# A change to a kernel

A Trainium2 kernel in raw Bass. Each change is traced through the code before it is run; then its result is given, and at the end why.

## The inputs

From the reference program:

~~~python
D_MODEL = 1024
BATCH = 1
SEQ = 512
DEPTH = 2
GRID_W = 64
CTX_LEN = 256
N_BRANCH = 4
BRANCH_W = D_MODEL // 2
GDN_HEADS = 4
GDN_DK = BRANCH_W // GDN_HEADS
GDN_DV = BRANCH_W // GDN_HEADS
GDN_CONV = 4
GDN_CHUNK = 64
HY_W = BRANCH_W
HY_ORDER = 2
HY_CONV = 3
HY_EMB = 33
HY_BANDS = (HY_EMB - 1) // 2
HY_FH = 64
HY_DECAY_TARGET = 1e-2
HY_FAST_PCT = 0.3
HY_SLOW_PCT = 1.5
HY_MIN_DECAY = math.log(HY_DECAY_TARGET) / HY_SLOW_PCT
HY_MAX_DECAY = math.log(HY_DECAY_TARGET) / HY_FAST_PCT
GQA_HEADS = 4
GQA_KV = 2
GQA_HD = BRANCH_W // GQA_HEADS
DIFF_HEADS = 4
DIFF_HD = BRANCH_W // DIFF_HEADS
DIFF_QK = DIFF_HD // 2
Q_BLOCK = 128
ROPE_THETA = 10000.0
EPS = 1e-6
ALPHA = (2.0 * DEPTH) ** 0.25
BETA = (8.0 * DEPTH) ** -0.25
N_IN = (3 * GDN_HEADS * GDN_DK + 4 * GDN_HEADS + BRANCH_W + 4 * HY_W + 2 * GQA_HEADS * GQA_HD + 2 * GQA_KV * GQA_HD
        + 4 * DIFF_HEADS * DIFF_QK + DIFF_HEADS * DIFF_HD + BRANCH_W + N_BRANCH * D_MODEL)
F32 = jnp.float32
~~~

The reference program's inputs, by name, type and shape:

~~~text
x: float32 [1, 512, 1024]
c: float32 [1, 1024]
ctx: float32 [1, 256, 1024]
c_ctx: float32 [1024]
w_ada: float32 [2, 1024, 3072]
b_ada: float32 [2, 3072]
w_in: float32 [2, 1024, 11792]
gdn_conv: float32 [2, 4, 1536]
gdn_a_log: float32 [2, 2, 4]
gdn_dt_bias: float32 [2, 2, 4]
gdn_norm: float32 [2, 128]
hy_conv: float32 [2, 3, 1536]
hy_w1: float32 [2, 33, 64]
hy_b1: float32 [2, 64]
hy_w2: float32 [2, 64, 64]
hy_b2: float32 [2, 64]
hy_w3: float32 [2, 64, 64]
hy_b3: float32 [2, 64]
hy_w4: float32 [2, 64, 2048]
hy_freq: float32 [2, 64]
hy_bias: float32 [2, 2, 512]
gqa_qn: float32 [2, 128]
gqa_kn: float32 [2, 128]
diff_lam: float32 [2, 4, 64]
diff_norm: float32 [2, 128]
w_br: float32 [2, 4, 512, 1024]
w_out: float32 [2, 1024, 1024]
ln_g: float32 [2, 1024]
ln_b: float32 [2, 1024]
~~~

## The kernel

This version passes the check below. Parts that the changes do not touch are left out, as marked.

~~~python
import math
from contextlib import ExitStack
import numpy as np
import concourse.bass as bass
from concourse import mybir
D = 1024
LAT, CTX = 512, 256
TOK = LAT + CTX
DEPTH = 2
BW = D // 2
HEADS, HD = 4, 128
KV = 2
# ... lines 13 to 17 left out
P = 128
KT = D // P
LT, CT = LAT // P, CTX // P
NT = LT + CT
# ... lines 22 to 28 left out
PAR_GC, PAR_HC, PAR_QN, PAR_KN, PAR_GN, PAR_DN, PAR_AL, PAR_DT, PAR_LAM, PAR_B, PAR_FR, NPAR = (
    0, 48, 84, 85, 86, 87, 88, 96, 104, 360, 363, 364)
C_ID, C_LE, C_GT, C_GE, C_LT, C_ONE, C_SWAP, C_EPS = range(8)
# ... lines 32 to 34 left out
ALU, ACT, AX = mybir.AluOpType, mybir.ActivationFunctionType, mybir.AxisListType
# ... lines 36 to 70 left out
    def done(self, ins, name):
        ins.then_inc(self.sems[name], 1)
        self.made[name] = self.made.get(name, 0) + 1
    def own(self, name):
        self.eng.wait_ge(self.sems[name], self.made[name])
    def step(self, ins, name):
        self.done(ins, name)
        self.own(name)
    def take(self, name, n=1):
        self.due[name] = self.due.get(name, 0) + n
        self.eng.wait_ge(self.sems[name], self.due[name])
# ... lines 82 to 90 left out
def trunk(nc, A, out):
    es = ExitStack()
    with es:
        def sb(name, shape, dt=f32, stack=es):
            return stack.enter_context(nc.sbuf_tensor("t_" + name, shape, dt))
# ... lines 96 to 118 left out
        ps = es.enter_context(nc.psum_tensor("ps", [P, 8, 512], f32))
        def slot(i):
            return ps[:, 2 * i:2 * i + 2, :].rearrange("p a b -> p (a b)")
        u_hi = sb("u_hi", [P, KT, TOK], f32r)
        with ExitStack() as m:
            u_lo = sb("u_lo", [P, KT, TOK], f32r, m)
# ... lines 125 to 130 left out
        cst = sb("cst", [P, 8, P])
        masks = sb("masks", [P, 2, LEVELS, P], u8)
        par = sb("par", [P, NPAR])
# ... lines 134 to 142 left out
        eps = cst[:, C_EPS, 0:1]
        eps128 = cst[:, C_EPS, 1:2]
# ... lines 145 to 167 left out
        with ExitStack() as m:
            qT, kT = sb("g_qT", [P, HEADS, TOK], stack=m), sb("g_kT", [P, HEADS, TOK], stack=m)
            gtok = sb("gtok", [P, NT, BW], stack=m)
            state = sb("state", [P, 2, BW], stack=m)
            ab = sb("ab", [P, NT, 16], stack=m)
            gs = sb("gs", [P, 10, NT * 8], stack=m)
            ec = sb("ec", [P, 5, NT * 8], stack=m)
            gsc = sb("gsc", [P, 4, NT * 8], stack=m)
            ssq = sb("ssq", [P, 4, NT * HEADS], stack=m)
            with ExitStack() as m2:
# ... lines 178 to 181 left out
                wab_hi, wab_lo = sb("wab_hi", [P, KT * 16], f32r, m2), sb("wab_lo", [P, KT * 16], f32r, m2)
            with ExitStack() as m2:
                grp = sb("grp", [P, 2, 7, BW], stack=m2)
        ktok = acc[:, 0:NT * BW].rearrange("p (i w) -> p i w", i=NT)
# ... lines 186 to 254 left out
        def _(sp):
# ... lines 256 to 299 left out
            for l in range(DEPTH):
# ... lines 301 to 322 left out
                sp.wait_ge(sems["ln_t"], KT * (l + 1))
# ... lines 324 to 379 left out
        def _(pe):
            ln = Lane(pe, sems)
            at, nslot, freed, owner = [0], [0], {}, {}
            def claim(*banks):
                for b in banks:
                    if b in owner:
                        name, n = owner.pop(b)
                        pe.wait_ge(sems[name], n)
            def lend(name, *banks):
                freed[name] = freed.get(name, 0) + 1
                for b in banks:
                    owner[b] = (name, freed[name])
# ... lines 392 to 400 left out
            def mm3(o, lh, ll, rh, rl, first, last):
                pe.matmul(o, lh, rh, start=first, stop=False)
                pe.matmul(o, lh, rl, start=False, stop=False)
                return pe.matmul(o, ll, rh, start=False, stop=last)
# ... lines 405 to 413 left out
            def project(full, reader):
# ... lines 415 to 423 left out
                lend(reader, 2 * i, 2 * i + 1)
            def spread(src, n, i, name, reader):
                claim(2 * i, 2 * i + 1)
# ... lines 427 to 429 left out
                lend(reader, 2 * i, 2 * i + 1)
            def network(l, i):
# ... lines 432 to 437 left out
                claim(6, 7)
# ... lines 439 to 442 left out
            def ada(l):
# ... lines 444 to 446 left out
                for n in range(6):
                    claim(n % 4)
                    for q in range(4):
                        r, _ = piece()
                        for kk in range(2):
                            k = 2 * q + kk
                            last = pe.matmul(ps[0:2, n % 4, :], cs[:, k, :], r[:, kk * 512:(kk + 1) * 512],
                                             start=k == 0, stop=k == KT - 1)
                        ln.done(last, "stream_used")
                    lend("ada_row", n % 4)
# ... lines 457 to 461 left out
                claim(4)
                for j in range(16):
                    last = pe.transpose(ps[:, 4, 2 * j:2 * j + 2], mrow[0:2, j * P:(j + 1) * P], cst[0:2, C_ID, 0:2])
                ln.done(last, "ada_t")
                lend("ada_mod", 4)
                if l:
                    network(l, 2)
            def filters(l):
# ... lines 470 to 472 left out
                def taps(x, t):
# ... lines 474 to 476 left out
                    claim(2 * i, 2 * i + 1)
# ... lines 478 to 482 left out
                    lend("f_ps", 2 * i, 2 * i + 1)
                for t in range(g[0][2]):
                    taps(0, t)
                for x, (st, t0, nt, o) in enumerate(g):
# ... lines 487 to 494 left out
            def forward(st, nt, zh, zl, reader, between=None):
                for m in range(4 if st == 0 else 1):
                    hi, lo = piece()
                    for mm in range(1 if st == 0 else 2):
                        i = nslot[0] % 2
                        nslot[0] += 1
                        claim(2 * i, 2 * i + 1)
                        for e in range(2):
                            for t in range(nt):
                                c0 = ((mm * 2 + e) * nt + t) * P
                                last = mm3(slot(i)[:, e * BW:(e + 1) * BW], hi[:, c0:c0 + P], lo[:, c0:c0 + P],
                                           zh(e, t), zl(e, t), t == 0, t == nt - 1)
                        lend(reader, 2 * i, 2 * i + 1)
# ... lines 508 to 510 left out
            def build_u(l):
                ln.take("ln_x", NT)
                for k in range(KT):
                    spread(lambda t: acc_t[:, t, k * P:(k + 1) * P], NT, k % 2, "ln_t", "ln_u")
                ln.take("ln_split", KT)
            def gdn_project(l):
                full = l == 0
                def after(j):
                    if j < 4:
                        ln.take("q_sq")
                        claim(4 + 2 * (j % 2))
                        for t in range(tiles(full)):
                            last = pe.matmul(ps[:, 4 + 2 * (j % 2), t:t + 1], gsq[:, j % 2, t * P:(t + 1) * P],
                                             ones[:, 0:1], start=True, stop=True)
                        ln.done(last, "q_sum")
                        lend("q_sum_ok", 4 + 2 * (j % 2))
# ... lines 527 to 555 stand in the diff
                def decays(t):
                    for d in range(2):
                        ln.take("g_gm")
                        claim(4 * d)
                        ln.done(pe.matmul(ps[:, 4 * d, :], cst[:, C_GE if d else C_LE, :], m_buf[:, d, :],
                                          start=True, stop=True), "g_d")
                        lend("g_ed", 4 * d)
                def k_by_k(t):
                    for d in range(2):
                        tok = slice(chunk(t, d) * P, (chunk(t, d) + 1) * P)
                        claim(4 * d)
                        ln.done(heads(4 * d, lambda h, c: kT[:, h, tok], lambda h, c: kT[:, h, tok]), "g_kk")
                        lend("g_m", 4 * d)
                def turn_m():
                    for d in range(2):
                        ln.take("g_m")
                        claim(4 * d)
                        ln.done(turn(4 * d, m_buf[:, d, :]), "g_mt")
                        lend("g_mt_ok", 4 * d)
                decays(0)
                k_by_k(0)
                turn_m()
                for t in range(NT):
                    cc = [chunk(t, d) for d in range(2)]
                    outs = [l == 0 or c < LT for c in cc]
                    for lv in range(1, LEVELS):
                        for d in range(2):
                            B = 4 * d
                            if lv == 1:
                                ln.take("g_mt_ok")
                                ln.take("g_x0")
                            else:
                                ln.take("g_x")
# ... lines 589 to 594 stand in the diff
                                pe.wait_ge(sems["g_s"], 11 * l + 1 + (2 * (t - 1) + d + 1 if t else 0))
                                claim(4 * d + 2)
                                ln.done(heads(4 * d + 2, lambda h, c: kT[:, h, tok], lambda h, c: state[:, d, c]),
                                        "g_ks")
                                lend("g_r", 4 * d + 2)
                            if t + 1 < NT:
                                turn_m()
                        for d in range(2):
                            B = 4 * d
                            ln.take("g_q_ok")
                            if lv > 1:
                                ln.take("g_y")
                            if lv < LEVELS - 1:
                                claim(B + 2)
                                ln.done(heads(B + 2, lambda h, c: grp[:, d, 4, c], lambda h, c: grp[:, d, 5, c]),
                                        "g_p")
                                lend("g_x", B + 2)
                            if lv <= IN_DVE:
                                lend("g_y")
                                continue
                            claim(B + 3)
                            ln.done(heads(B + 3, lambda h, c: grp[:, d, 5, c], lambda h, c: grp[:, d, 4, c]), "g_pt")
                            lend("g_y", B + 3)
                        if lv == 1:
                            for d in range(2):
                                if outs[d]:
                                    B, tok = 4 * d, slice(cc[d] * P, (cc[d] + 1) * P)
                                    claim(B + 3)
                                    ln.done(heads(B + 3, lambda h, c: qT[:, h, tok], lambda h, c: kT[:, h, tok]),
                                            "g_qk")
                                    lend("g_a", B + 3)
                        if lv == 2:
                            for d in range(2):
                                if outs[d]:
                                    ln.take("g_a")
                                    claim(4 * d)
                                    ln.done(turn(4 * d, grp[:, d, 0, :]), "g_at")
# ... lines 632 to 639 stand in the diff
                        ln.take("g_r")
                        claim(B + 2)
                        ln.done(heads(B + 2, lambda h, c: grp[:, d, 4, c], lambda h, c: grp[:, d, 0, c]), "g_vn")
                        lend("g_vn_ok", B + 2)
                    for d in range(2):
                        B, tok = 4 * d, slice(cc[d] * P, (cc[d] + 1) * P)
                        if outs[d]:
                            claim(B)
                            ln.done(heads(B, lambda h, c: qT[:, h, tok], lambda h, c: state[:, d, c]), "g_oi")
                            lend("g_o1", B)
                            ln.take("g_at_ok")
                        ln.take("g_vn_ok")
                        if t < NT - 1:
                            ln.take("g_ktail")
                            claim(B + 1)
                            ln.done(heads(B + 1, lambda h, c: grp[:, d, 3, c], lambda h, c: grp[:, d, 5, c]), "g_su")
                            lend("g_s", B + 1)
                        if outs[d]:
                            claim(B + 3)
                            ln.done(heads(B + 3, lambda h, c: grp[:, d, 6, c], lambda h, c: grp[:, d, 5, c]), "g_oa")
                            lend("g_o2", B + 3)
            def out_norm(l, tok):
                ln.take("on_x", tiles(l == 0))
                for h in range(HEADS):
                    spread(lambda t: tok[:, t, h * P:(h + 1) * P], tiles(l == 0), 2 + h % 2, "on_t", "on_ok")
            def merge(l):
# ... lines 666 to 669 left out
                for p in range(4):
# ... lines 671 to 673 left out
                    for dd in range(2):
                        i = 2 + dd
                        claim(2 * i, 2 * i + 1)
                        for k in range(BT):
                            for a, b in segs(full):
                                c0 = (dd * BT + k) * P
                                last = mm3(slot(i)[:, a:b], hi[:, c0:c0 + P], lo[:, c0:c0 + P],
                                           b_hi[:, k, a:b], b_lo[:, k, a:b], k == 0, k == BT - 1)
                        ln.done(last, "stream_used" if dd else "mg_br")
                        lend("mg_acc", 2 * i, 2 * i + 1)
            def hyena(l):
# ... lines 685 to 691 left out
                for o in range(2):
# ... lines 693 to 698 left out
                    for st, t0, nt in streams(l):
# ... lines 700 to 702 left out
                        claim(4, 5, 6, 7)
                        for q in range(4 if st == 0 else 1):
                            hi, lo = piece()
                            for mm in range(1 if st == 0 else 2):
                                m = q if st == 0 else mm
                                ln.take("hy_y")
                                for j in range(4):
                                    for e in range(2):
                                        c0 = (mm * 2 + e) * w
                                        last = mm3(ps[:, 4 + j, 0:w], y_hi[:, m, e, j * P:(j + 1) * P],
# ... lines 713 to 715 left out
                        for j in range(4):
                            lend("hy_inv", 4 + j)
# ... lines 718 to 720 left out
            def attend(l, diff):
                full = l == 0
                nqk = 8 if diff else 6
                def after(j):
# ... lines 725 to 729 left out
                    claim(6)
                    ln.done(pe.matmul(ps[:, 6, :], swap, pT[:, j % 2, 0:LAT], start=True, stop=True), "at_sw")
                    if diff:
                        lend("at_qk", 6)
                        return
                    ln.take("at_sq")
                    if j < 4:
                        claim(7)
# ... lines 738 to 741 left out
                        lend("at_qk", 6, 7)
# ... lines 743 to 856 left out
        def _(act):
# ... lines 858 to 875 left out
            def run(o, i, f, **kw):
                return act.activation(o, i, f, **kw)
# ... lines 878 to 883 left out
            def deviation():
                ln.take("ln_var")
                ln.done(run(rstd[:, :], mv[:, :, 1], ACT.Sqrt, bias=eps), "ln_sd")
# ... lines 887 to 904 left out
            def filters(l):
                for st, t0, nt, o in groups(l):
                    for m in range(4 if st == 0 else 1):
                        pieces_used()
                        for mm in range(1 if st == 0 else 2):
# ... lines 910 to 913 left out
                            ln.step(run(hstage[:, n % 2, :], s, ACT.Copy, scale=1.0 / (nt * P)), "f_stage")
# ... lines 915 to 919 left out
            def build_u(l):
                for k in range(KT):
                    ln.take("ln_t")
                    ln.lag("ln_split", 2)
                    for r, (a, b) in enumerate(segs(True)):
                        last = run(uf[:, k % 2, a:b], slot(k % 2)[:, a:b], ACT.Identity,
                                   scale=mod[:, 8 + k, r:r + 1], bias=mod[:, k, r:r + 1])
                    ln.done(last, "ln_u")
            def gdn_project(l):
                def tok(j):
                    if j < 4:
                        return
                    h, dst = j % 4, ktok if j < 8 else vtok
                    ln.take("kv_t")
                    ln.done(run(dst[:, :, h * P:(h + 1) * P],
                                slot(2 + j % 2)[:, 0:TOK].rearrange("p (t c) -> p t c", t=NT), ACT.Copy), "kv_tok")
                for j in range(12):
                    w = width(l == 0 or j >= 4)
                    pieces_used()
                    s = next_slot()
                    ln.done(run(gcv[:, j % 2, 0:w], s[:, 0:w], ACT.Copy, scale=par[:, 4 * j + 1:4 * j + 2]), "cv_tap")
                    ln.take("cv_done")
                    if j < 4:
                        ln.step(run(qT[:, j, 0:w], gcv[:, j % 2, 0:w], ACT.Silu), "act_step")
                        ln.lag("q_sum", 2)
                        ln.done(run(gsq[:, j % 2, 0:w], qT[:, j, 0:w], ACT.Square), "q_sq")
# ... lines 946 to 964 stand in the diff
                        ln.take("g_d")
                        ln.done(run(grp[:, d, 1, :], ps[:, 4 * d, :], ACT.Exp), "g_ed")
                def turned_m():
                    for d in range(2):
                        ln.take("g_mt")
                        ln.done(run(grp[:, d, 2, :], ps[:, 4 * d, :], ACT.Copy), "g_mt_ok")
                decays()
                turned_m()
                for t in range(NT):
                    outs = [l == 0 or chunk(t, d) < LT for d in range(2)]
                    for lv in range(1, LEVELS):
                        for d in range(2):
                            ln.take("g_q")
                            ln.done(run(grp[:, d, 5, :], ps[:, 4 * d + 1, :], ACT.Copy), "g_q_ok")
                        if lv == 2:
                            for d in range(2):
                                if outs[d]:
                                    ln.take("g_at")
                                    ln.done(run(grp[:, d, 6, :], ps[:, 4 * d, :], ACT.Copy), "g_at_ok")
                        if lv == 3 and t + 1 < NT:
                            decays()
                        if lv == LEVELS - 1 and t + 1 < NT:
                            turned_m()
                    for d in range(2):
                        ln.take("g_vn")
                        ln.done(run(grp[:, d, 5, :], ps[:, 4 * d + 2, :], ACT.Copy), "g_vn_ok")
            def out_norm(l, ss, w):
                n = HEADS * tiles(l == 0)
                ln.take("on_ss")
                ln.done(run(ss[:, 1, 0:n], ss[:, 0, 0:n], ACT.Sqrt, scale=1.0 / HD, bias=eps), "on_sd")
                for h in range(HEADS):
                    ln.take("on_t")
                    ln.done(run(oT[:, h, 0:width(l == 0)], slot(2 + h % 2)[:, 0:width(l == 0)], ACT.Copy, scale=w),
                            "on_ok")
            def merge(l):
# ... lines 1000 to 1007 left out
                for p in range(4):
                    for dd in range(2):
# ... lines 1010 to 1012 left out
                        ln.done(run(sg[:, dd, 0:w], s[:, 0:w], ACT.Sigmoid), "mg_sg")
                    pieces_used(1)
            def conv_tap(l, ftile, j, last=False):
# ... lines 1016 to 1023 left out
                ln.done(run(hcv[:, j % 2, 0:w], s[:, 0:w], ACT.Copy, scale=par[:, c:c + 1]), "cv_tap")
# ... lines 1025 to 1045 left out
            def attend(l, diff):
                nqk, nv = (8, 4) if diff else (6, 2)
                def late(j):
# ... lines 1049 to 1054 left out
                    elif not diff and j >= 4:
                        ln.take("at_sum")
                        act.wait_ge(sems["at_qk"], qk0 + j)
                        ln.done(run(atok[:, 1:3, :].rearrange("p a b -> p (a b)")[:, 0:TOK], slot(2)[:, 0:TOK],
                                    ACT.Sqrt, scale=1.0 / HD, bias=eps), "at_rs")
# ... lines 1060 to 1092 left out
                def exps(n):
# ... lines 1094 to 1097 left out
                    for c in range(nh):
# ... lines 1099 to 1101 left out
                        ln.done(run(prob[:, i % (2 * nh), 0:nk], slot(i % 2)[:, 0:nk], ACT.Exp, scale=sc,
                                    bias=amx[:, 0, 4 + i % 4:5 + i % 4], accum_out=amx[:, 1, i % 4:i % 4 + 1]), "at_exp")
# ... lines 1104 to 1156 left out
        def _(dve):
# ... lines 1158 to 1164 left out
            def tt(o, a, b, op):
                return dve.tensor_tensor(o, a, b, op)
            def ts(o, a, s1, s2, op0, op1=None):
                if op1 is None:
                    return dve.tensor_scalar(o, a, s1, None, op0)
                return dve.tensor_scalar(o, a, s1, s2, op0, op1)
            def stt(o, a, s, b, op0, op1):
                return dve.scalar_tensor_tensor(out=o, in0=a, scalar=s, in1=b, op0=op0, op1=op1)
            def step(ins):
                ln.step(ins, "dve_step")
# ... lines 1175 to 1203 left out
            def rows_turned():
# ... lines 1205 to 1209 left out
                ln.done(ts(mod[:, 8:16, :], t[:, 8:16, :], 1.0, None, ALU.add), "ada_mod")
            def stats(i):
                layer_stats(acc_t[:, i, :], bst[:, i, :, :], mv[:, i, :], "ln_var" if i == NT - 1 else "dve_step")
            def normed():
                ln.take("ln_sd")
                step(dve.reciprocal(rstd[:, :], rstd[:, :]))
                for i in range(NT):
                    ln.done(ts(acc_t[:, i, :], acc_t[:, i, :], mv[:, i, 0:1], rstd[:, i:i + 1], ALU.subtract, ALU.mult),
# ... lines 1218 to 1261 left out
            def filters(l):
# ... lines 1263 to 1265 left out
                for x, (st, t0, nt, o) in enumerate(g):
# ... lines 1267 to 1269 left out
                    for t in range(nt):
# ... lines 1271 to 1277 left out
                        tt(sdf[:, 0, :], hfb[:, 0, :], hfb[:, 1, :], ALU.add)
                        step(tt(sdf[:, 1, :], hfb[:, 0, :], hfb[:, 1, :], ALU.subtract))
                        if t == 0:
                            step(tt(sdf[0:1, 0, :], sdf[0:1, 0, :], hyb[:, o * BW:(o + 1) * BW], ALU.add))
# ... lines 1282 to 1287 left out
            def build_u(l):
                for k in range(KT):
                    ln.take("ln_u")
                    split(uf[:, k % 2, :], u_hi[:, k, :], u_lo[:, k, :], "ln_split")
            def conv(s, cv, full, taps, c0, signal):
                ln.take("cv_tap")
                todo = [(a, b, x) for x in range(taps) if x != 1 for a, b in segs(full)]
                for n, (a, b, x) in enumerate(todo):
                    w = par[:, c0 + x:c0 + x + 1]
                    if x == 0:
                        ins = stt(cv[:, a + 1:b], s[:, a:b - 1], w, cv[:, a + 1:b], ALU.mult, ALU.add)
                    else:
                        ins = stt(cv[:, a:b - x + 1], s[:, a + x - 1:b], w, cv[:, a:b - x + 1], ALU.mult, ALU.add)
# ... lines 1301 to 1304 left out
            def gdn_project(l):
                full = l == 0
                dve.wait_ge(sems["ld_ab"], 16 * (l + 1))
                step(dve.memset(ssq[:, 0, :], 1.0))
                split(wab[:, :], wab_hi[:, :], wab_lo[:, :], "ab_w")
                def late(j):
                    if j < 4:
                        ln.take("q_sum")
# ... lines 1313 to 1354 stand in the diff
                ln.take("cum_exp")
                for d in range(2):
                    def dirs(x):
                        return x.rearrange("p (t d h) -> p t d h", t=NT, d=2)[:, :, d, :]
                    up = dirs(ec[:, 2 * d, :])
                    rq = ssq[:, 2, :].rearrange("p (t h) -> p t h", t=NT)
                    step(tt(dirs(gsc[:, 2, :]), up, rq, ALU.mult))
                    step(ts(dirs(gsc[:, 3, :]), up, -1.0, None, ALU.mult))
            def gdn_scan(l):
                g9 = gs[:, 9, :]
                def log_decays(t, d):
                    c = chunk(t, d)
                    m = cst[:, C_LT if d else C_GT, :]
                    for h in range(HEADS):
                        i = c * 8 + d * 4 + h
                        last = ts(m_buf[:, d, h * P:(h + 1) * P], m, g9[:, i:i + 1], None, ALU.mult)
                    ln.done(last, "g_gm")
                def each(f):
                    for h in range(HEADS):
                        last = f(h, slice(h * P, (h + 1) * P))
                    return last
                def m_of(t):
                    for d in range(2):
                        i0 = chunk(t, d) * 8 + d * 4
                        ln.take("g_ed")
                        ln.take("g_kk")
                        ln.step(each(lambda h, s: stt(m_buf[:, d, s], ps[:, 4 * d, s],
                                                      gsc[:, 1, i0 + h:i0 + h + 1], grp[:, d, 1, s],
                                                      ALU.mult, ALU.mult)), "g_m")
                def first_x(d):
                    x = by_head(grp[:, d, 3, :])
                    step(dve.tensor_copy(x, over_heads(ident)))
                    step(dve.copy_predicated(x, over_heads(masks[:, d, 0, :]), by_head(m_buf[:, d, :])))
                    ln.step(dve.transpose(grp[:, d, 4, :], grp[:, d, 3, :]), "g_x0")
                def results(t):
                    for d in range(2):
                        B, c = 4 * d, chunk(t, d)
                        i0 = c * 8 + d * 4
                        if l == 0 or c < LT:
                            ln.take("g_oi")
                            ln.step(each(lambda h, s: stt(gtok[:, c, s], ps[:, B, s], gsc[:, 2, i0 + h:i0 + h + 1],
                                                          gtok[:, c, s], ALU.mult, ALU.add)), "g_o1")
                            ln.take("g_oa")
                            ln.step(tt(gtok[:, c, :], ps[:, B + 3, :], gtok[:, c, :], ALU.add), "g_o2")
                for d in range(2):
                    log_decays(0, d)
                m_of(0)
                for d in range(2):
                    first_x(d)
                for t in range(NT):
                    cc = [chunk(t, d) for d in range(2)]
                    outs = [l == 0 or c < LT for c in cc]
                    if t:
                        results(t - 1)
                    for lv in range(1, LEVELS):
                        for d in range(2):
                            B = 4 * d
                            x, y = by_head(grp[:, d, 3, :]), by_head(grp[:, d, 4, :])
                            if lv < LEVELS - 1:
                                ln.take("g_p")
                                ln.step(dve.copy_predicated(x, over_heads(masks[:, d, lv, :]),
                                                            by_head(ps[:, B + 2, :])), "g_x")
                            if lv <= IN_DVE:
                                ln.step(dve.transpose(grp[:, d, 4, :], grp[:, d, 3, :]), "g_y")
                                continue
                            ln.take("g_pt")
                            ln.step(dve.copy_predicated(y, over_heads(masks[:, 1 - d, lv, :]),
                                                        by_head(ps[:, B + 3, :])), "g_y")
                        if lv == 1:
                            for d in range(2):
                                if outs[d]:
                                    B, c = 4 * d, cc[d]
                                    ln.take("g_qk")
                                    step(each(lambda h, s: stt(grp[:, d, 0, s], ps[:, B + 3, s],
                                                               ssq[:, 2, c * HEADS + h:c * HEADS + h + 1],
                                                               grp[:, d, 1, s], ALU.mult, ALU.mult)))
                                    a = by_head(grp[:, d, 0, :])
                                    ln.done(tt(a, a, over_heads(cst[:, C_LE if d else C_GE, :]), ALU.mult), "g_a")
# ... lines 1433 to 1441 stand in the diff
                                ln.take("g_ks")
                                step(each(lambda h, s: stt(grp[:, d, 0, s], ps[:, 4 * d + 2, s],
                                                           gsc[:, 3, i0 + h:i0 + h + 1], vtok[:, c, s],
# ... lines 1445 to 1455 stand in the diff
                            ln.step(each(lambda h, s: stt(state[:, d, s], state[:, d, s],
                                                          ec[:, 4, i0 + h:i0 + h + 1], ps[:, 4 * d + 1, s],
                                                          ALU.mult, ALU.add)), "g_s")
                            first_x(d)
                results(NT - 1)
            def out_norm(l, tok, ss, tmp):
                nt = tiles(l == 0)
                for i in range(nt):
                    step(tt(tmp, tok[:, i, :], tok[:, i, :], ALU.mult))
                    ins = dve.tensor_reduce(ss[:, 0, i * HEADS:(i + 1) * HEADS], by_head(tmp), AX.X, ALU.add)
# ... lines 1466 to 1470 left out
                step(dve.reciprocal(ss[:, 1, 0:nt * HEADS], ss[:, 1, 0:nt * HEADS]))
                for i in range(nt):
                    x = by_head(tok[:, i, :])
                    r = ss[:, 1, i * HEADS:(i + 1) * HEADS].unsqueeze(2).broadcast_to([P, HEADS, P])
                    ln.done(tt(x, x, r, ALU.mult), "on_x")
            def merge(l, first):
# ... lines 1477 to 1484 left out
                for p in range(4):
# ... lines 1486 to 1488 left out
                    for dd in range(2):
# ... lines 1490 to 1496 left out
                        else:
                            step(tt(yv[:, 0:w], s[:, 0:w], sg[:, dd, 0:w], ALU.mult))
                            ln.step(tt(acc_f[:, k, 0:w], acc_f[:, k, 0:w], yv[:, 0:w], ALU.add), "mg_acc")
            def hyena(l):
# ... lines 1501 to 1508 left out
                for o in range(2):
# ... lines 1510 to 1518 left out
                    for st, t0, n in streams(l):
                        nf = 4 if st == 0 else 2
                        for m in range(nf):
# ... lines 1522 to 1533 left out
                            step(tt(ht[:, 1, :], ht[:, 1, :], ht[:, 2, :], ALU.add))
# ... lines 1535 to 1544 left out
            def attend(l, diff):
# ... lines 1546 to 1551 left out
                if diff:
                    lp = par[:, PAR_LAM:PAR_LAM + 4 * DQK].rearrange("p (i c) -> p i c", i=4)
                    for i in range(2):
                        step(tt(lamt[:, :], lp[:, 2 * i, :], lp[:, 2 * i + 1, :], ALU.mult))
                        ln.step(dve.tensor_reduce(lam[:, i:i + 1], lamt[:, :], AX.X, ALU.add),
# ... lines 1557 to 1703 left out
def shape_tables():
# ... lines 1705 to 1708 left out
    cst = np.zeros((P, 8, P), f)
# ... lines 1710 to 1718 left out
    for lv in range(LEVELS):
# ... lines 1720 to 1761 left out
def lay_out(x):
    L = DEPTH
# ... lines 1764 to 1774 left out
    par = np.zeros((L, P, NPAR), np.float32)
# ... lines 1776 to 1806 left out
~~~

## The check

Each version is built for the chip and then run in the instruction-level simulator with its race detector on. The run must end, and the outputs must be finite and agree with the reference within bounds. A version can fail by a data race, a semaphore race, a deadlock, NaN or inf, wrong values, a read of memory that it has not written, or a refusal by the build. The simulator fills memory that was never written with NaN and refuses most reads of bytes that still belong to an earlier tile.

## Change 1, to the kernel above

~~~diff
--- before.py
+++ after.py
@@ -527,29 +527,30 @@
                     else:
                         ln.take("cv_silu")
                         spread(lambda t: gsl[:, j % 2, t * P:(t + 1) * P], NT, 2 + j % 2, "kv_t", "kv_tok")
+                ln.take("ab_w")
+                claim(7)
+                for t in range(NT):
+                    for k in range(KT):
+                        last = mm3(ps[:, 7, t * 16:(t + 1) * 16], u_hi[:, k, t * P:(t + 1) * P],
+                                   u_lo[:, k, t * P:(t + 1) * P], wab_hi[:, k * 16:(k + 1) * 16],
+                                   wab_lo[:, k * 16:(k + 1) * 16], k == 0, k == KT - 1)
+                ln.done(last, "ab_ps")
+                lend("ab_act", 7)
                 for j in range(12):
                     project(full or j >= 4, "cv_done")
                     if j:
                         after(j - 1)
+                    if j == 4:
+                        ln.take("ab_g")
+                        claim(5)
+                        for x, c in enumerate((C_LE, C_GT, C_GE, C_LT, C_ONE)):
+                            last = pe.matmul(ps[:, 5, 48 * x:48 * x + 48], cst[:, c, :], gs[:, 9, :], start=True, stop=True)
+                        ln.done(last, "cum_ps")
+                        lend("cum_exp", 5)
                 after(11)
-                ln.take("ab_w")
-                claim(0, 1)
-                for t in range(NT):
-                    for k in range(KT):
-                        last = mm3(ps[:, 0, t * 16:(t + 1) * 16], u_hi[:, k, t * P:(t + 1) * P],
-                                   u_lo[:, k, t * P:(t + 1) * P], wab_hi[:, k * 16:(k + 1) * 16],
-                                   wab_lo[:, k * 16:(k + 1) * 16], k == 0, k == KT - 1)
-                ln.done(last, "ab_ps")
-                lend("ab_act", 0, 1)
                 ln.take("k_norm")
                 for h in range(HEADS):
                     spread(lambda t: ktok[:, t, h * P:(h + 1) * P], NT, 1 + h % 3, "k_t", "k_t_ok")
-                ln.take("ab_g")
-                claim(0)
-                for x, c in enumerate((C_LE, C_GT, C_GE, C_LT, C_ONE)):
-                    last = pe.matmul(ps[:, 0, 48 * x:48 * x + 48], cst[:, c, :], gs[:, 9, :], start=True, stop=True)
-                ln.done(last, "cum_ps")
-                lend("cum_exp", 0)
                 ln.take("k_t_ok", HEADS)
             def gdn_scan(l):
                 freed["g_s"] = freed.get("g_s", 0) + 1
@@ -589,6 +590,8 @@
                             claim(B + 1)
                             ln.done(heads(B + 1, lambda h, c: grp[:, d, 2, c], lambda h, c: grp[:, d, 3, c]), "g_q")
                             lend("g_q_ok", B + 1)
+                        if lv == 4 and t + 1 < NT:
+                            k_by_k(t + 1)
                         if lv == LEVELS - 1:
                             for d in range(2):
                                 tok = slice(cc[d] * P, (cc[d] + 1) * P)
@@ -632,8 +635,6 @@
                                     lend("g_at_ok", 4 * d)
                         if lv == 3 and t + 1 < NT:
                             decays(t + 1)
-                        if lv == 4 and t + 1 < NT:
-                            k_by_k(t + 1)
                     for d in range(2):
                         B = 4 * d
                         ln.take("g_y")
@@ -946,19 +947,24 @@
                     else:
                         ln.done(run(gsl[:, j % 2, :], gcv[:, j % 2, :], ACT.Silu), "cv_silu")
                     tok(j - 1)
+                    if j == 2:
+                        ln.take("ab_z")
+                        run(gs[:, 4, :], gs[:, 2, :], ACT.Exp, scale=-1.0)
+                        run(gs[:, 8, 0:8], par[:, PAR_AL:PAR_AL + 8], ACT.Exp)
+                        ln.done(run(gsc[:, 0, :].rearrange("p (t c) -> p t c", t=NT), ab[:, :, 8:16], ACT.Sigmoid),
+                                "ab_act")
+                    if j == 4:
+                        ln.take("cum_ps")
+                        ln.done(run(ec[:, :, :], ps[:, 5, 0:240].rearrange("p (x c) -> p x c", x=5), ACT.Exp),
+                                "cum_exp")
+                    if j == 10:
+                        ln.take("k_sum")
+                        run(ssq[:, 2, :], ssq[:, 0, :], ACT.Sqrt, scale=float(HD), bias=eps128)
+                        ln.done(run(ssq[:, 3, :], ssq[:, 1, :], ACT.Sqrt, bias=eps), "k_sd")
                 tok(11)
-                ln.take("k_sum")
-                run(ssq[:, 2, :], ssq[:, 0, :], ACT.Sqrt, scale=float(HD), bias=eps128)
-                ln.done(run(ssq[:, 3, :], ssq[:, 1, :], ACT.Sqrt, bias=eps), "k_sd")
-                ln.take("ab_z")
-                run(gs[:, 4, :], gs[:, 2, :], ACT.Exp, scale=-1.0)
-                run(gs[:, 8, 0:8], par[:, PAR_AL:PAR_AL + 8], ACT.Exp)
-                ln.done(run(gsc[:, 0, :].rearrange("p (t c) -> p t c", t=NT), ab[:, :, 8:16], ACT.Sigmoid), "ab_act")
                 for h in range(HEADS):
                     ln.take("k_t")
                     ln.done(run(kT[:, h, :], slot(1 + h % 3)[:, 0:TOK], ACT.Copy), "k_t_ok")
-                ln.take("cum_ps")
-                ln.done(run(ec[:, :, :], ps[:, 0, 0:240].rearrange("p (x c) -> p x c", x=5), ACT.Exp), "cum_exp")
             def gdn_scan(l):
                 def decays():
                     for d in range(2):
@@ -1313,42 +1319,53 @@
                         t = tiles(full)
                         dst = ssq[:, 0, :].rearrange("p (t h) -> p t h", h=HEADS)[:, 0:t, j]
                         ln.done(dve.tensor_copy(dst, ps[:, 4 + 2 * (j % 2), 0:t]), "q_sum_ok")
+                kh = ktok.rearrange("p i (h d) -> p (i h) d", h=HEADS)
+                g = [gs[:, i, :] for i in range(10)]
+                def log_decay_argument():
+                    ln.take("ab_ps")
+                    step(dve.tensor_copy(ab[:, :, :].rearrange("p t c -> p (t c)"), ps[:, 7, 0:NT * 16]))
+                    g0 = g[0].rearrange("p (t c) -> p t c", t=NT)
+                    step(tt(g0, ab[:, :, 0:8], par[:, PAR_DT:PAR_DT + 8].unsqueeze(1).broadcast_to([P, NT, 8]),
+                            ALU.add))
+                    step(ts(g[1], g[0], -1.0, None, ALU.mult))
+                    step(ts(g[3], g[0], 0.0, None, ALU.max))
+                    ln.done(tt(g[2], g[0], g[1], ALU.max), "ab_z")
+                def log_decay():
+                    ln.take("ab_act")
+                    step(ts(g[5], g[4], 2.0, None, ALU.add))
+                    step(dve.reciprocal(g[5], g[5]))
+                    step(tt(g[6], g[4], g[5], ALU.mult))
+                    step(tt(g[7], g[6], g[6], ALU.mult))
+                    step(ts(g[9], g[7], 1.0 / 19, 1.0 / 17, ALU.mult, ALU.add))
+                    for c in range(7, -1, -1):
+                        step(tt(g[9], g[9], g[7], ALU.mult))
+                        step(ts(g[9], g[9], 1.0 / (2 * c + 1), None, ALU.add))
+                    step(tt(g[9], g[9], g[6], ALU.mult))
+                    step(stt(g[9], g[9], 2.0, g[3], ALU.mult, ALU.add))
+                    ea = gs[:, 8, 0:8].unsqueeze(1).broadcast_to([P, NT, 8])
+                    g9 = g[9].rearrange("p (t c) -> p t c", t=NT)
+                    step(tt(g9, g9, ea, ALU.mult))
+                    ln.done(ts(g[9], g[9], -1.0, None, ALU.mult), "ab_g")
                 for j in range(12):
                     ln.piece()
                     conv(next_slot(), gcv[:, j % 2, :], full or j >= 4, 4, 4 * j, "cv_done")
                     if j:
                         late(j - 1)
-                ln.take("kv_tok", 8)
-                kh = ktok.rearrange("p i (h d) -> p (i h) d", h=HEADS)
-                sq = gtok[:, :, :].rearrange("p i (h d) -> p (i h) d", h=HEADS)
-                step(tt(gtok[:, :, :], ktok, ktok, ALU.mult))
-                ln.step(dve.tensor_reduce(ssq[:, 1, :], sq, AX.X, ALU.add), "k_sum")
-                ln.take("ab_ps")
-                step(dve.tensor_copy(ab[:, :, :].rearrange("p t c -> p (t c)"), ps[:, 0, 0:NT * 16]))
-                g = [gs[:, i, :] for i in range(10)]
-                g0 = g[0].rearrange("p (t c) -> p t c", t=NT)
-                step(tt(g0, ab[:, :, 0:8], par[:, PAR_DT:PAR_DT + 8].unsqueeze(1).broadcast_to([P, NT, 8]), ALU.add))
-                step(ts(g[1], g[0], -1.0, None, ALU.mult))
-                step(ts(g[3], g[0], 0.0, None, ALU.max))
-                ln.done(tt(g[2], g[0], g[1], ALU.max), "ab_z")
-                ln.take("ab_act")
-                step(ts(g[5], g[4], 2.0, None, ALU.add))
-                step(dve.reciprocal(g[5], g[5]))
-                step(tt(g[6], g[4], g[5], ALU.mult))
-                step(tt(g[7], g[6], g[6], ALU.mult))
-                step(ts(g[9], g[7], 1.0 / 19, 1.0 / 17, ALU.mult, ALU.add))
-                for c in range(7, -1, -1):
-                    step(tt(g[9], g[9], g[7], ALU.mult))
-                    step(ts(g[9], g[9], 1.0 / (2 * c + 1), None, ALU.add))
-                step(tt(g[9], g[9], g[6], ALU.mult))
-                step(stt(g[9], g[9], 2.0, g[3], ALU.mult, ALU.add))
-                ea = gs[:, 8, 0:8].unsqueeze(1).broadcast_to([P, NT, 8])
-                g9 = g[9].rearrange("p (t c) -> p t c", t=NT)
-                step(tt(g9, g9, ea, ALU.mult))
-                ln.take("k_sd")
-                step(dve.reciprocal(ssq[:, 2:4, :], ssq[:, 2:4, :]))
-                ln.done(tt(kh, kh, ssq[:, 3, :].unsqueeze(2).broadcast_to([P, NT * HEADS, P]), ALU.mult), "k_norm")
-                ln.done(ts(g[9], g[9], -1.0, None, ALU.mult), "ab_g")
+                    if j == 1:
+                        log_decay_argument()
+                    if j == 3:
+                        log_decay()
+                    if j == 9:
+                        ln.take("kv_tok", 4)
+                        step(tt(gtok[:, :, :], ktok, ktok, ALU.mult))
+                        sq = gtok[:, :, :].rearrange("p i (h d) -> p (i h) d", h=HEADS)
+                        ln.step(dve.tensor_reduce(ssq[:, 1, :], sq, AX.X, ALU.add), "k_sum")
+                    if j == 11:
+                        ln.take("k_sd")
+                        step(dve.reciprocal(ssq[:, 2:4, :], ssq[:, 2:4, :]))
+                        ln.done(tt(kh, kh, ssq[:, 3, :].unsqueeze(2).broadcast_to([P, NT * HEADS, P]), ALU.mult),
+                                "k_norm")
+                ln.take("kv_tok", 4)
                 step(ts(gsc[:, 1, :], gsc[:, 0, :], -1.0, None, ALU.mult))
                 step(dve.memset(gtok[:, :, :], 0.0))
                 ln.step(dve.memset(state[:, :, :], 0.0), "g_s")
@@ -1433,9 +1450,9 @@
                         if lv == 2 and t + 1 < NT:
                             for d in range(2):
                                 log_decays(t + 1, d)
+                        if lv == 4 and t + 1 < NT:
+                            m_of(t + 1)
                         if lv == LEVELS - 2:
-                            if t + 1 < NT:
-                                m_of(t + 1)
                             for d in range(2):
                                 c = cc[d]
                                 i0 = c * 8 + d * 4
@@ -1445,11 +1462,12 @@
                                                            ALU.mult, ALU.add)))
                                 ln.done(each(lambda h, s: ts(grp[:, d, 0, s], grp[:, d, 0, s],
                                                              gsc[:, 0, i0 + h:i0 + h + 1], None, ALU.mult)), "g_r")
-                                if t < NT - 1:
-                                    ln.done(each(lambda h, s: ts(grp[:, d, 3, s], ktok[:, c, s],
-                                                                 ec[:, 2 * d + 1, i0 + h:i0 + h + 1], None,
-                                                                 ALU.mult)), "g_ktail")
                     if t < NT - 1:
+                        for d in range(2):
+                            i0 = cc[d] * 8 + d * 4
+                            ln.done(each(lambda h, s: ts(grp[:, d, 3, s], ktok[:, cc[d], s],
+                                                         ec[:, 2 * d + 1, i0 + h:i0 + h + 1], None, ALU.mult)),
+                                    "g_ktail")
                         for d in range(2):
                             i0 = cc[d] * 8 + d * 4
                             ln.take("g_su")
~~~

### Trace

1. Hunks in order.
 - PE `gdn_project`: the ab matmuls move ahead of the loop and from bank 0 to bank 7 (`ab_w`, `ab_ps`, `ab_act`). The cumulative matmuls move to j == 4 and to bank 5 (`ab_g`, `cum_ps`, `cum_exp`).
 - PE scan: `k_by_k(t + 1)` moves within lv 4, from after the g_p/g_pt work to after the two g_q products (banks 0 and 4, `g_kk`, `g_m`).
 - ACT: `ab_act` at j == 2, `cum_exp` at j == 4, `k_sd` at j == 10; all were after the loop.
 - DVE: `log_decay_argument` at j == 1, `log_decay` at j == 3, k sums at j == 9, k norm at j == 11; `kv_tok` is taken as 4 + 4.
 - DVE scan: `m_of(t + 1)` goes to lv 4, and the `g_ktail` write of `grp[:, d, 3]` goes after the level loop.

2. Are the inputs of the early ab matmul ready? `build_u` on PE ends with `ln.take("ln_split", KT)`, so u_hi and u_lo are split. `ln.take("ab_w")` covers wab_hi and wab_lo, which DVE writes at the head of its own `gdn_project`, before any conv. DVE waits there only for `ld_ab`. The SP line that loads it is left out, so whether SP could place it behind pieces that the projections must consume is not shown. Nothing printed puts it there.

3. Bank 7. `claim(7)` waits for any recorded owner, and `lend("ab_act", 7)` records count 1 in layer 0 and 2 in layer 1. `after(0..3)` use banks 4, 6, 4, 6. `after(4)` claims 4 and 5. `after(5)` claims 6 and 7 and so waits for `ab_act`. ACT raises that after `ab_z`, which DVE raises after copying bank 7 into `ab` with a `step`. The six groups of 16 columns each run k = 0..7 before the next starts. The Trainium skill's PSUM page says a start clears bits over the bank, not data, so finished groups keep their sums.

4. Bank 5. At j == 4 PE has done project(4) and after(3), the latter in bank 6. It takes `ab_g`, claims 5, writes 240 columns and lends to `cum_exp`. after(4) claims 4 and 5 and waits for the ACT read `ps[:, 5, 0:240]`. The reader names bank 5 too, and DVE reads `ps[:, 7, 0:NT * 16]`, so the moved numbers match on every side. Projection slots are `slot(0)` and `slot(1)` by the two-slot scheme, though the lines of `project` are left out. The new products leave the slot counter alone.

5. Is there a cycle in the first trips?
 - DVE j=1: conv(1), late(0) needs q_sum 1, which PE gives after project(1); then `ab_ps`, which PE gave first. It raises `ab_z`.
 - ACT j=2: its `cv_done` wait needs DVE conv(2), which follows `ab_z`. Its `ab_z` take is then met, and `ab_act` rises.
 - DVE j=3: conv(3) needs ACT tap 3, after the j == 2 block. late(2) needs PE after(2), in PE trip 3. `ab_act` is present, so `ab_g` rises.
 - PE j=4: project(4) needs an older cv_done, after(3) needs q_sq 4, then `ab_g`. None needs DVE trip 4.
 - ACT j=4: cv_done 5 comes from DVE conv(4), then `cum_ps` from PE trip 4. PE after(4) comes one trip later.
 
 The waits all point backwards, so no cycle.

6. Late trips. DVE j=9 takes `kv_tok` to 4. ACT raises the fourth in tok(7), at its j=8, and conv(9) already needed ACT j=9. Those four are the k heads, since `j < 8` selects ktok. ACT j=10 waits for `k_sum`; DVE raises it in trip 9, before conv(10). DVE j=11 waits for `k_sd`, raised in ACT trip 10. `ktok` is then scaled in place while ACT still writes only vtok. In layer 1 the waits are 12 and 16, from the same single producer, ACT. No wait can be met by another engine's increment.

7. Does `k_sd` read all of `ssq[:, 0, :]`? late(3) writes head 3 in DVE trip 4 with `q_sum_ok`; `k_sum` follows many self-waited DVE steps later. In layer 1 only four tiles are written, and `dve.memset(ssq[:, 0, :], 1.0)` fills the rest. `ssq[:, 1, :]` is written by the reduction itself. The moved gtok squares are a scratch use that ends before `memset(gtok)`: the reduction is an `ln.step`.

8. gs and gsc. ACT writes gs 4, gs 8 and gsc 0 before `ab_act`; DVE reads gs 4 and 8 after it. gs 2 is complete at `ab_z`. gs 9 is complete at `ab_g`, with the factor `ea` now followed by the negation: the same product. In between, the multiply is a `step`. In layer 1 ACT overwrites gsc 0 only after `ab_z`, and ec only after `cum_ps`, both later on DVE than the layer 0 scan that read them.

9. What order did the old late `cum_exp` give that is lost? It stood behind the four `k_t_ok`, so DVE formerly entered the scan after every key transpose. Now DVE may write gsc 2 and gsc 3 while PE transposes ktok; `m_buf` in `log_decays(0, d)` comes after them. The first two are separate tiles. `m_buf` is declared in left-out lines. All gsl reads precede `kv_tok` 8, which DVE still takes, and u reads precede it on PE. The next DVE writes, m_of(0) into `m_buf` and first_x into grp, wait for `g_ed`, and ACT reaches that after k_t_ok. Nothing printed joins m_buf to ktok or kT.

10. wab lives in the space later given to grp. Its reads now end earlier, and the first grp write still follows `g_d`.

11. Scan, middle trip t=2. PE lv 3 ends with decays(3) into banks 0 and 4, lent to `g_ed`. At lv 4 PE issues two g_q, then k_by_k(3) claims 4*d and waits for `g_ed`. ACT reaches that after its two lv 3 copies and `g_d`: both already issued. DVE in lv 4 needs `g_p`, which PE issues afterwards with no need of m_of; then m_of(3) takes g_ed and g_kk. `g_m` rises before PE `turn_m` at the last level. No cycle.

12. Is m_buf overwritten early? log_decays(3) at lv 2 wrote it, PE read it in decays(3), and `g_ed` follows that read. m_of(3) replaces it. first_x for trip 3 reads it at the end of trip 2, after the `ln.step`. grp 1's trip-2 use ended with `g_a` at lv 1. At t=0 the preamble supplies the first m_buf; at t=NT-1 all of these are guarded by `t + 1 < NT`.

13. g_ktail. grp 3 is last read as x by PE in the last level's g_q. DVE has since taken `g_ks`, issued after it, and the last `g_pt`; the TensorE page has matmuls complete in program order. PE's later g_p, g_pt and g_vn read grp 4, 5 and 0, not 3. PE takes `g_ktail` after `g_vn_ok`, immediately before g_su. DVE issues both ktail writes before waiting for `g_su`, so neither holds the other. first_x overwrites grp 3 only after that direction's g_su. Counts stay at two per trip with t < NT - 1, and `cc[d]` and i0 select the same chunk as before.

14. Operands: DVE and ACT read fp32 PSUM; the moved products keep their shapes inside one bank. No new tile is added, so no space grows.

15. Nothing found fails. The riskiest new access is the lv 4 reuse of banks 0 and 4 together with m_buf; `claim(4 * d)` against `g_ed`, and `ln.take("g_kk")` in m_of, close it. What stays open is where m_buf lies and when SP loads the ab weights. The forecast is a pass.

Verdict before the run: it passes the check (chance of passing: 86 in 100).

### Result

The version passed the check.

## Why change 1 passed

A near version deadlocked:

~~~text
DeadlockException: Deadlock detected!
simulate(): machine quiescent with 32 timeline(s) still parked — deadlock:
  core 0 I-165: parked on SemWait { wait: SyncWait { sync_type: semaphore, id: 102, ant_name: Some("w_ready"), wait_mode: sem_ge_imm, wait_value: Some(20), wait_reg: None }, receive_overhead_ns: 0 }
  core 0 I-19195: parked on SemWait { wait: SyncWait { sync_type: semaphore, id: 132, ant_name: Some("kv_t"), wait_mode: sem_ge_imm, wait_value: Some(1), wait_reg: None }, receive_overhead_ns: 8 }
[cut]
~~~

From that version to this one (the hunks that bear on the fault; 4 others are left out):

~~~diff
--- before.py
+++ after.py
@@ -954,5 +954,5 @@
                         ln.done(run(gsc[:, 0, :].rearrange("p (t c) -> p t c", t=NT), ab[:, :, 8:16], ACT.Sigmoid),
                                 "ab_act")
-                    if j == 5:
+                    if j == 4:
                         ln.take("cum_ps")
                         ln.done(run(ec[:, :, :], ps[:, 5, 0:240].rearrange("p (x c) -> p x c", x=5), ACT.Exp),
~~~

The tightest place is bank 5. PE lends it at j == 4 with `lend("cum_exp", 5)`. In its next trip `after(4)` spreads into slot `2 + j % 2` = 2, which is banks 4 and 5, so `claim` waits for ACT's `cum_exp` before the transposes that raise the first `kv_t`. ACT calls `tok(j - 1)` ahead of its j blocks. With `if j == 4:` that call is `tok(3)`, which returns at `if j < 4`, so ACT takes `cum_ps`, reads bank 5 and raises `cum_exp`. One trip later `tok(4)` takes `kv_t`.

The near version had `if j == 5:`. There `tok(4)` came first, waiting for `kv_t` 1, while PE could not raise it without `cum_exp`, which stood behind that wait. The message prints the ACT side, I-19195 parked on `kv_t` at 1. PE's wait on `cum_exp` lies in the cut part and is likely. The `w_ready` wait at 20 is likely a consequence.

The rule comes from the code: ACT must release a lent bank before it waits for work that claims that bank. Four other hunks of that diff are not printed, so what they change is not shown; the stop at the first `kv_t` is in layer 0's projection, before any scan. The printed hunk alone was not run.

On a chip. No chip run of this version is shown, and a pass in the simulator leaves that open.

The trace in hindsight. Steps 4 and 5 decided it: after(4) "claims 4 and 5 and waits for the ACT read", and ACT's `cum_ps` block precedes PE's after(4) by a trip. Step 5 did not spell out that `tok(4)` would stand in front at j == 5, and step 15 ranked the lv 4 scan reuse as riskier than this.

Step 13 is false in "PE's later g_p": after the last level's g_q no g_p is issued, because of `if lv < LEVELS - 1`; g_ks, g_pt and g_vn follow, and none reads grp 3.

The pass settles, for the simulator, the two doubts left open on left-out lines: where m_buf lies (step 9) and when SP loads the ab weights (step 2). Step 10's account of wab's space also leans partly on left-out lines.

To carry over. When a matmul moved into a software-pipelined loop borrows a bank that a later trip claims, check that the engine reading it releases it before that engine's own first wait for the later trip's result, down to the order of calls within one trip.
